# A change to a kernel

A Trainium2 kernel in Tile. Each change is traced through the code before it is run; then its result is given, and at the end why.

## The inputs

From the reference program:

~~~python
D_MODEL = 1024
BATCH = 1
SEQ = 2048
DEPTH = 1
DEC_BATCH = 8
DEC_SEQ = 8
PAST_LEN = 2048
PAGE_SIZE = 128
HEAD_DIM = 64
MIX_WIDTH = D_MODEL
A_W = MIX_WIDTH // 2
B_W = MIX_WIDTH - A_W
H_ATTN = A_W // HEAD_DIM
H_RWKV = B_W // HEAD_DIM
BRANCHES = ((128, 1), (512, 4), (2048, 16))
MAX_WINDOW = 2048
MAX_DIL = 16
Q_BLOCK = 128
NUM_BUCKETS = 32
MAX_DISTANCE = 2048
LORA_W = 64
LORA_A = 64
LORA_G = 160
N_SHIFT = 3 * B_W + LORA_W + LORA_A + LORA_G
N_IN = 3 * A_W + N_SHIFT
D_FF = 4 * D_MODEL
RMS_EPS = 1e-6
GN_EPS = 64e-5
NEG_INF = -1e30
kernel_name = 'hybrid_dilated_attn_rwkv7_step'
f32 = jnp.float32
_drawn_inputs = setup_inputs
def setup_inputs(seed: int = 0) -> dict:
    key = jax.random.key(seed)
    ks = jax.random.split(key, 32)
    L = DEPTH
    lw = min(MAX_WINDOW, PAST_LEN)
    nrm = lambda kk, shape, s: jax.random.normal(kk, shape, f32) * s
    return {
        'x_prompt': nrm(ks[0], (BATCH, SEQ, D_MODEL), 1.0),
        'x_sample': nrm(ks[1], (DEC_BATCH, DEC_SEQ, D_MODEL), 1.0),
        'cache_k_win': nrm(ks[2], (L, DEC_BATCH, lw, H_ATTN, HEAD_DIM), 1.0),
        'cache_v_win': nrm(ks[3], (L, DEC_BATCH, lw, H_ATTN, HEAD_DIM), 1.0),
        'state_wkv': nrm(ks[4], (L, DEC_BATCH, H_RWKV, HEAD_DIM, HEAD_DIM), 0.3),
        'state_shift': nrm(ks[5], (L, DEC_BATCH, N_SHIFT), 1.0),
        'bias_table': nrm(ks[6], (NUM_BUCKETS, H_ATTN), 0.5),
        'ln1_g': 1.0 + nrm(ks[7], (L, D_MODEL), 0.02),
        'w_in': nrm(ks[8], (L, D_MODEL, N_IN), D_MODEL ** -0.5),
        'q_norm_g': 1.0 + nrm(ks[9], (L, HEAD_DIM), 0.02),
        'k_norm_g': 1.0 + nrm(ks[10], (L, HEAD_DIM), 0.02),
        'mu_shift': jax.random.uniform(ks[11], (L, N_SHIFT), f32),
        'w0': jax.random.uniform(ks[12], (L, B_W), f32, -6.0, 1.0),
        'w_lora2': nrm(ks[13], (L, LORA_W, B_W), 0.1),
        'a0': nrm(ks[14], (L, B_W), 0.5),
        'a_lora2': nrm(ks[15], (L, LORA_A, B_W), 0.1),
        'g_lora2': nrm(ks[16], (L, LORA_G, B_W), LORA_G ** -0.5),
        'k_k': 0.85 + nrm(ks[17], (L, B_W), 0.05),
        'k_a': 1.0 + nrm(ks[18], (L, B_W), 0.05),
        'r_k': nrm(ks[19], (L, H_RWKV, HEAD_DIM), 0.1),
        'lnx_g': 1.0 + nrm(ks[20], (L, B_W), 0.02),
        'lnx_b': nrm(ks[21], (L, B_W), 0.02),
        'w_out': nrm(ks[22], (L, D_MODEL, D_MODEL), D_MODEL ** -0.5),
        'ln2_g': 1.0 + nrm(ks[23], (L, D_MODEL), 0.02),
        'w_mlp1': nrm(ks[24], (L, D_MODEL, D_FF), D_MODEL ** -0.5),
        'w_mlp2': nrm(ks[25], (L, D_FF, D_MODEL), D_FF ** -0.5),
    }
def setup_inputs(seed=0):
    import zlib
    import numpy as np
    out = dict(_drawn_inputs(seed))
    spreads = {}
    factors = {'q_norm_g': 154.715,
     'lnx_g': 21.77,
     'lnx_b': 23.059,
     'ln2_g': 9.632,
     'bias_table': 7.164,
     'r_k': 5.125}
    for name, (base, spread) in spreads.items():
        noise = np.random.default_rng([zlib.crc32(name.encode()), seed]).standard_normal(out[name].shape)
        drawn = base * np.exp(spread * noise) if base else spread * noise
        out[name] = __import__('jax').numpy.asarray(drawn.astype(out[name].dtype))
    for name, factor in factors.items():
        out[name] = (out[name] * factor).astype(out[name].dtype)
    return out
~~~

## The kernel

This version passes the check below. Parts that the changes do not touch are left out, as marked.

~~~python
from contextlib import ExitStack
import math
import numpy as np
import concourse.bass as bass
import concourse.tile as tile
from concourse import mybir
F32 = mybir.dt.float32
F32R = mybir.dt.float32r
AF = mybir.ActivationFunctionType
ALU = mybir.AluOpType
AX = mybir.AxisListType
PSUM = bass.MemoryType.PSUM
DRAM = bass.MemoryType.DRAM
P = 128
D = 1024
KT = D // P
T = 2048
NS = 64
NG = 4
GT = 512
UT = 256
C = 32
DECAY = math.exp(-0.5)
NEG = -1e30
def bc(ap, axis, n):
    a = ap.unsqueeze(axis)
    shape = list(a.shape)
    shape[axis] = n
    return a.broadcast_to(shape)
def host_inputs(inp):
# ... lines 31 to 47 left out
    def fm(a, n):
        z = np.zeros(n * P, np.float32)
        z[:a.size] = np.asarray(a).ravel()
        return f(z.reshape(n, P).T)
# ... lines 52 to 55 left out
    out["qkg"] = f(np.stack([np.tile(inp["q_norm_g"][0], 2), np.tile(inp["k_norm_g"][0], 2)], 1))
# ... lines 57 to 76 left out
    for ty in range(2):
# ... lines 78 to 83 left out
        for ty in range(2):
# ... lines 85 to 98 left out
def _bucket(dist):
    dist = np.maximum(dist, 0)
    large = 16 + (np.log(np.maximum(dist, 1) / 16) / math.log(2048 / 16) * 16).astype(np.int32)
    return np.where(dist < 16, dist, np.minimum(large, 31)).astype(np.int32)
BRANCH = ((128, 1), (512, 4), (2048, 16))
def _onehot():
    z = np.zeros((33, 3, 384), np.float32)
    for b, (w, d) in enumerate(BRANCH):
        for x in range(384):
            j = 255 - x
            if 0 <= j <= 128:
                z[_bucket(np.array(j * d)), b, x] = 1
            else:
                z[32, b, x] = NEG
    return z
def _sample_onehot():
    z = np.zeros((33, 3 * 528 + 1544), np.float32)
    def put(col, dist, d):
        j = dist // d
        if dist % d == 0 and 0 <= j <= 128:
            z[_bucket(np.array(dist)), col] = 1
        else:
            z[32, col] = NEG
# ... lines 122 to 127 left out
OUTS = {
# ... lines 129 to 137 left out
def build(tc, I, O, dbg=None, upto=9):
    nc = tc.nc
    ctx = ExitStack()
    with ctx:
        _build(ctx, tc, nc, I, O, dbg or {}, upto)
def _build(ctx, tc, nc, I, O, dbg, upto):
    V, S, PE, G = nc.vector, nc.scalar, nc.tensor, nc.gpsimd
    def stt(out, in0, scalar, in1, op0, op1):
        V.scalar_tensor_tensor(out=out, in0=in0, scalar=scalar, in1=in1, op0=op0, op1=op1)
    def tsc(out, in0, s1, s2, op0, op1):
        V.tensor_scalar(out, in0, s1, s2, op0, op1)
    def tt(out, a, b, op):
        V.tensor_tensor(out, a, b, op)
    def act(out, in_, func, bias=0.0, scale=1.0, **kw):
        S.activation(out, in_, func, bias=bias, scale=scale, **kw)
    def pool(**kw):
        if kw.get("space") is not DRAM:
            kw["reuse_waits"] = "tile"
        return tc.tile_pool(**kw)
# ... lines 157 to 159 left out
    ident = const.tile([P, P], F32, name="ident")
    ones = const.tile([P, P], F32, name="ones")
    G.memset(ones, 1.0)
    mhalf = const.tile([P, 32], F32, name="mhalf")
# ... lines 164 to 166 left out
    ln1 = c1.tile([P, KT], F32, name="ln1")
    def cload(name, shape=None, eng=nc.sync):
        t = c1.tile(list(I[name].shape) if shape is None else shape, F32, name="c_" + name)
        eng.dma_start(out=t, in_=I[name])
        return t
    qhD = dram.tile([4, P, T], F32, name="qhD")
    qlD = dram.tile([4, P, T], F32, name="qlD")
    khD = dram.tile([4, P, T], F32, name="khD")
    klD = dram.tile([4, P, T], F32, name="klD")
    vD = dram.tile([T, 512], F32, name="vD")
    vSD = dram.tile([NS, 512], F32, name="vSD")
    qSD = dram.tile([4, P, NS], F32, name="qSD")
    kSD = dram.tile([4, P, NS], F32, name="kSD")
    xsD = dram.tile([15, P, T + NS], F32, name="xsD")
    mixA = dram.tile([4, P, T + NS], F32, name="mixA")
    mixR = dram.tile([4, P, T + NS], F32, name="mixR")
    rw = ph1.enter_context(pool(name="rw", bufs=1))
    rw2 = ph1.enter_context(pool(name="rw2", bufs=2))
    rw3 = ph1.enter_context(pool(name="rw3", bufs=2))
    drw = ph1.enter_context(pool(name="drw", bufs=2, space=DRAM))
# ... lines 187 to 192 left out
    NZ = 3
    ND = 4
    zt = [rw.tile([P, 2, 4, 64], F32, name=f"z{i}") for i in range(NZ)]
    for z in zt:
        G.memset(z, 0.0)
    dt_ = [rw.tile([P, 2, 4, 64], F32, name=f"d{i}") for i in range(ND)]
    tz_ = [rw.tile([P, 2, 4, 4, C], F32, name=f"tz{i}") for i in range(2)]
    for z in tz_:
        G.memset(z, 0.0)
    def ms():
        return pms.tile([P, 512], F32, name="ms", tag="ms")
    def cs_():
        return pch.tile([P, 512], F32, name="cs", tag="cs")
    def pj():
        return ppj.tile([P, 512], F32, name="pj", tag="pj")
    def split(src, hi, lo):
        act(hi, src, AF.Copy)
        tt(lo, src, hi.bitcast(F32), ALU.subtract)
    def norm1(g):
        n = GT + NS if g == 0 else GT
        ntile = 5 if g == 0 else 4
        ssq2 = rw2.tile([P, 2, 5], F32, name="ssq")
        V.memset(ssq2, 1.0)
        ssq = ssq2
        if g == 0:
            xb = nt.tile([P, KT, GT + NS], F32, name="xb", tag="nl").rearrange("p k t -> p (k t)")
        for i in range(ntile):
# ... lines 220 to 226 left out
            for hf in range(2):
                xt = wp.tile([P, 512], F32, name="xt", tag="qn", bufs=3)
# ... lines 229 to 236 left out
        rst = rw2.tile([P, 5], F32, name="rst")
        G.tensor_tensor(rst, ssq, mhalf[:, 0:5], ALU.pow)
        rb = [pj(), pj()] if g == 0 else [pj()]
        for i in range(ntile):
            m = P if i < 4 else NS
            dg = rw2.tile([P, P], F32, name="dg")
            tsc(dg[:m, :m], ident[:m, :m], rst[:m, i:i + 1], None, ALU.mult, ALU.bypass)
            PE.matmul(rb[i // 4][:, (i % 4) * P:(i % 4) * P + m], ones[:m], dg[:m, :m], start=True, stop=True)
        nh = nt.tile([P, KT, GT + NS], F32R, name="nh")
        nl = nt.tile([P, KT, GT + NS], F32R, name="nl")
        for k in range(KT):
            xg = wp.tile([P, GT + NS], F32, name="xg", tag="xg", bufs=3)
# ... lines 249 to 254 left out
    def wpanel(src, m):
        sh = list(src.shape)
        wr = wp.tile(sh, F32, name="wr", tag="wr")
        nc.sync.dma_start(out=wr, in_=src)
        wh = wp.tile(sh, F32R, name="wh", tag="wh", bufs=5)
        wl = wp.tile(sh, F32R, name="wl", tag="wl", bufs=5)
        split(wr[:, :, :m], wh[:, :, :m], wl[:, :, :m])
        return wh, wl
    def rproj(g, j, nh, nl):
# ... lines 264 to 274 left out
        dst = wp.tile([P, GT + NS], F32, name="xst", tag="xg", bufs=3)
        for ps, (c0, n) in zip(pss_, chunks):
# ... lines 277 to 291 left out
    def lora_prep(xl, n):
        th = rw.tile([P, UT], F32, name="th", tag="t0")
        act(th[0:64, :n], xl[0:64, :n], AF.Tanh)
        sw = rw.tile([P, UT], F32R, name="sw")
        act(sw[0:64, :n], th[0:64, :n], AF.Copy)
        tt(sw[64:128, :n], th[0:64, :n], sw[0:64, :n].bitcast(F32), ALU.subtract)
        sa = rw.tile([P, UT], F32R, name="sa")
        act(sa[64:128, :n], xl[64:128, :n], AF.Copy)
        tt(sa[0:64, :n], xl[64:128, :n], sa[64:128, :n].bitcast(F32), ALU.subtract)
        return sw, sa
    def gate_prep(gt, x1, x2, n):
        sgh = rw.tile([P, UT], F32R, name="sgh", tag="t1")
        sgl = rw.tile([P, UT], F32R, name="sgl", tag="t2")
        sgt = rw.tile([96, UT], F32R, name="sgt", tag="t3")
        t = rw.tile([P, UT], F32, name="gt", tag="t0")
# ... lines 307 to 309 left out
        t2 = rw.tile([P, UT], F32, name="gt2", tag="t0")
# ... lines 311 to 323 left out
    def prep(st, p, n, r, k, v, sample):
        nch = n // C
        L1, BK, GC, qP, b1, gt, vsc = st["L1"], st["BK"], st["GC"], st["qP"], st["b1"], st["gt"], st["vsc"]
        sw, sa = st["lora"]
        c3 = lambda ap: ap.rearrange("p (c t) -> p c t", t=C)
# ... lines 329 to 332 left out
        t0 = rw.tile([P, UT], F32, name="t0", tag="t0")
# ... lines 334 to 338 left out
        Gm = rw.tile([P, 8, C + 1], F32, name="Gm", tag="Gm")
        G.memset(Gm[:, :nch, 0:1], 1.0)
        act(Gm[:, :nch, 1:], c3(t0[:, :n]), AF.Exp, scale=-DECAY)
        t1 = rw.tile([P, UT], F32, name="t1", tag="t1")
# ... lines 343 to 347 left out
        t2 = rw.tile([P, UT], F32, name="t2", tag="t2")
        act(t2[:, :n], za[:, :n], AF.Tanh, bias=a0h[:, p:p + 1], scale=0.5)
        t3 = rw.tile([P, UT], F32, name="t3", tag="t3")
        act(t3[:, :n], t2[:, :n], AF.Identity, bias=oka[:, p:p + 1], scale=hka[:, p:p + 1])
        tt(t3[:, :n], t3[:, :n], k, ALU.mult)
        tt(BK[:, p, :nch, C:], c3(t3[:, :n]), c3(t1[:, :n]), ALU.mult)
        stt(t1[:, :n], k, hkk[:, p:p + 1], t1[:, :n], ALU.mult, ALU.mult)
        stt(BK[:, p, :nch, :C], c3(t2[:, :n]), 1.0, c3(t1[:, :n]), ALU.add, ALU.mult)
        for ty, rr in ((0, slice(0, 64)), (1, slice(64, 128))):
            stt(L1[rr, ty, p, :nch, :C], c3(k)[rr], nkk[rr, p:p + 1], Gm[rr, :nch, :C], ALU.mult, ALU.mult)
            tt(L1[rr, ty, p, :nch, C:], c3(r)[rr], Gm[rr, :nch, 1:], ALU.mult)
        act(t2[:, :n], k, AF.Square, scale=kkv[:, p:p + 1])
        ssp = ms()
        for c in range(nch):
            PE.matmul(ssp[32 * p:32 * p + 32, c:c + nch + 1:nch], t2[:, c * C:(c + 1) * C], sel2, start=True, stop=True, tile_position=(0, 32 * p))
        tsc(qP[32 * p:32 * p + 32, :2 * nch], ssp[32 * p:32 * p + 32, :2 * nch], 1e-24, None, ALU.max, ALU.bypass)
# ... lines 364 to 376 left out
        vs = rw.tile([P, 2, P], F32, name="vs", bufs=2)
        act(vs[:, :n // P, :].rearrange("p i f -> p (i f)"), vt[:, :n], AF.Copy)
        nc.sync.dma_start(out=vsc[0:n].rearrange("(i q) f -> q i f", q=P)[:, :, ps_], in_=vs[:, :n // P, :])
    bvD = dram.tile([8, P, 3, 384], F32, name="bvD")
    NSV = 3 * 528 + 1544
    svD = dram.tile([8, 8, NSV], F32, name="svD")
    def bias_vectors():
        btab = c1.tile([33, 8], F32, name="btab")
        nc.sync.dma_start(out=btab, in_=I["btab"])
        bv1 = dram.tile([8, 3, 384], F32, name="bv1")
        def by_distance(src, n):
            oh = wp.tile([P, 512], F32, name="oh", tag="qn", bufs=3)
            nc.sync.dma_start(out=oh[:33, :n], in_=src)
            ps = pj()
            PE.matmul(ps[:8, :n], btab, oh[:33, :n], start=True, stop=True)
            sb = wp.tile([P, 512], F32, name="sb", tag="qn", bufs=3)
            act(sb[:8, :n], ps[:8, :n], AF.Copy)
            return sb
# ... lines 395 to 403 left out
    def new_unit():
        return dict(
            L1=rw2.tile([P, 2, 4, 8, 64], F32, name="L1"),
            BK=rw2.tile([P, 4, 8, 64], F32, name="BK"),
            GC=rw2.tile([P, 4, 8], F32, name="GC"),
            qP=rw2.tile([P, 16], F32, name="qP"),
            b1=rw2.tile([P, 4, UT], F32, name="b1"),
            gt=rw2.tile([P, 4, UT], F32, name="gt"),
            vsc=drw.tile([UT, 512], F32, name="vsc"),
        )
    def core(st, n, sample, g, fill):
        nch = n // C
        L1, BK, GC, qP, b1, gt, vsc = st["L1"], st["BK"], st["GC"], st["qP"], st["b1"], st["gt"], st["vsc"]
        np_ = 8 * nch
        V.reciprocal(qP[:, :2 * nch], qP[:, :2 * nch])
        qt = ms()
        PE.transpose(qt[:2 * nch, :P], qP[:, :2 * nch], ident)
        qts = rw2.tile([16, P], F32, name="qts")
        act(qts[:2 * nch], qt[:2 * nch, :P], AF.Copy)
        qd = drw.tile([16, P], F32, name="qd")
        nc.sync.dma_start(out=qd[:2 * nch], in_=qts[:2 * nch])
        qv = rw2.tile([P, C], F32, name="qv")
        nc.sync.dma_start(out=qv[:np_], in_=qd[:2 * nch].rearrange("a (p s) -> (a p) s", s=C))
        mtd = drw.tile([2, nch, 4, C, C], F32, name=f"mtd{nch}")
        for p in range(4):
            for h in range(nch // 8):
                ps = ms()
                for c in range(8):
                    cc = h * 8 + c
                    o = slice(c * 64, (c + 1) * 64)
                    PE.matmul(ps[64:128, o], BK[0:64, p, cc, :], L1[0:64, 0, p, cc, :], start=True, stop=True, tile_position=(0, 64))
                    PE.matmul(ps[0:64, o], BK[64:128, p, cc, :], L1[64:128, 1, p, cc, :], start=True, stop=True, tile_position=(64, 0))
                cs = slice(h * 8, h * 8 + 8)
                for ty, rr in ((0, slice(64, 128)), (1, slice(0, 64))):
                    tt(L1[rr, ty, p, cs, :], ps[rr, :].rearrange("p (c t) -> p c t", t=64), bc(cmask[rr], 1, 8), ALU.mult)
                fill(1)
            for ty, r0 in ((0, 64), (1, 0)):
                nc.sync.dma_start(out=mtd[ty, :, p].rearrange("c s t -> s c t"), in_=L1[r0:r0 + C, ty, p, :nch, :C])
        mt = rw.tile([P, C, C], F32, name="mt", tag="mt")
        nc.sync.dma_start(out=mt[:np_], in_=mtd.rearrange("y c p s t -> (y c p) s t"))
        for ty, r0 in ((0, 64), (1, 0)):
            G.memset(L1[r0:r0 + C, ty, :, :nch, :C], 0.0)
        def dprep(c, ci):
            tp = cs_()
            tpv = tp.rearrange("p (a f) -> p a f", a=4)
            for p in range(4):
                PE.transpose(tpv[:, p, :], BK[:, p, c:c + 2, :].rearrange("p c t -> p (c t)"), ident)
            de, do = dt_[ci % ND], dt_[(ci + 1) % ND]
            act(de[64:128, 0], tpv[0:64, :, 0:64], AF.Copy)
            act(de[0:64, 1], tpv[0:64, :, 64:128], AF.Copy)
            act(do[64:128, 0], tpv[64:128, :, 0:64], AF.Copy)
            act(do[0:64, 1], tpv[64:128, :, 64:128], AF.Copy)
        def vload(c, ci):
            z = zt[ci % NZ]
            vv = vsc[c * C:(c + 1) * C].rearrange("t (p f) -> t p f", p=4)
            nc.sync.dma_start(out=z[96:128, 0], in_=vv[:, :, 0:64])
            nc.sync.dma_start(out=z[32:64, 1], in_=vv[:, :, 64:128])
            if sample:
                nc.sync.dma_start(out=z[0:64, 0], in_=I["wkv0"][0:64, c])
                nc.sync.dma_start(out=z[64:128, 1], in_=I["wkv0"][64:128, c])
        ci0 = core.count
# ... lines 465 to 469 left out
        xt = mt
        tmp = rw.tile([P, 256], F32, name="itmp")
        L = 8 if sample else C
        for s in range(1, L - 1):
# ... lines 474 to 476 left out
            tt(xt[:np_, 0:s, s + 1:L], xt[:np_, 0:s, s + 1:L], tv, ALU.add)
            fill(1)
        V.memset(xt[:np_].rearrange("p a b -> p (a b)")[:, 0:C * C:C + 1], 1.0)
        xtd = drw.tile([2, nch, 4, C, C], F32, name=f"xtd{nch}")
        nc.sync.dma_start(out=xtd.rearrange("y c p s t -> (y c p) s t"), in_=xt[:np_])
        def tload(c, ci):
            tz = tz_[(ci // 4) % 2]
            for p in range(4):
                for ty in range(2):
                    nc.sync.dma_start(out=tz[32 * p:32 * p + 32, ty, p], in_=xtd[ty, c:c + 4, p].rearrange("c s t -> s c t"))
        tload(0, ci0)
        fill(7)
        def norm(c, yps):
            y8 = yps.rearrange("p c t f -> p (c t) f")
            mean = rw2.tile([P, 8], F32, name="mean")
            V.tensor_reduce(mean, y8, AX.X, ALU.add)
            tsc(mean, mean, 1.0 / 64, None, ALU.mult, ALU.bypass)
            yc = rw.tile([P, 8, 64], F32, name="yc", tag="w", bufs=3)
            tt(yc, y8, bc(mean, 2, 64), ALU.subtract)
            yield
            ysq = rw.tile([P, 8, 64], F32, name="ysq", tag="w", bufs=3)
            act(ysq, yc, AF.Square)
            yield
            var = rw2.tile([P, 8], F32, name="var")
            V.tensor_reduce(var, ysq, AX.X, ALU.add)
            tsc(var, var, 1.0 / 64, 64e-5, ALU.mult, ALU.add)
            rs = rw2.tile([P, 8], F32, name="rs")
            G.tensor_tensor(rs, var, mhalf[:, 0:8], ALU.pow)
            yield
            yield
            tt(yc, yc, bc(rs, 2, 64), ALU.mult)
            yield
            yt = cs_()
            ytv = yt.rearrange("p (h c t) -> p c h t", h=4, c=4)
            for i in range(4):
                PE.transpose(ytv[:, i], yc[:, 2 * i:2 * i + 2, :].rearrange("p a f -> p (a f)"), ident)
            mo = rw.tile([P, 4, P], F32, name="mo", tag="w", bufs=3)
            yield
            if sample:
                cs = slice((c - 3) * 8, (c + 1) * 8)
                for p in range(4):
                    y3 = yt[:, p * P:(p + 1) * P].rearrange("p (b i) -> p b i", i=C)[:, :, :8]
                    c8 = lambda ap: ap.rearrange("p (b i) -> p b i", i=8)
                    stt(c8(mo[:, p, :C]), y3, lxg[:, p:p + 1], c8(gt[:, p, cs]), ALU.mult, ALU.mult)
                tt(mo[:, :, :C], mo[:, :, :C], b1[:, :, cs], ALU.add)
                nc.sync.dma_start(out=mixR[:, :, T + (c - 3) * 8:T + (c + 1) * 8].rearrange("h p t -> p h t"), in_=mo[:, :, :C])
            else:
                cs = slice((c - 3) * C, (c + 1) * C)
                for p in range(4):
                    stt(mo[:, p, :], yt[:, p * P:(p + 1) * P], lxg[:, p:p + 1], gt[:, p, cs], ALU.mult, ALU.mult)
                tt(mo, mo, b1[:, :, cs], ALU.add)
                t0_ = g * UT + (c - 3) * C
                nc.sync.dma_start(out=mixR[:, :, t0_:t0_ + P].rearrange("h p t -> p h t"), in_=mo)
        pend = []
        def slot(n):
            for it in pend[:1]:
                if next(it, 0) == 0:
                    pend.remove(it)
            fill(n)
        yps = None
        for c in range(nch):
            ci = ci0 + c
            tz = tz_[(ci // 4) % 2]
            z, zn, d = zt[ci % NZ], zt[(ci + 1) % NZ], dt_[ci % ND]
            pu = pch.tile([P, 512], F32, name="pu")
            pa = pu[:, 0:128].rearrange("p (t f) -> p t f", t=2)
            ua = pu[:, 256:512].rearrange("p (h f) -> p h f", h=4)
            sp = pu[:, 0:256].rearrange("p (h f) -> p h f", h=4)
            for ty in range(2):
                for p in range(4):
                    PE.matmul(pa[32 * p:32 * p + 32, ty], L1[:, ty, p, c, :C], z[:, ty, p], start=True, stop=True, tile_position=(0, 32 * p))
            pq = rw2.tile([P, 2, 64], F32, name="pq")
            tt(pq, pa, bc(qP[:, :2 * nch].rearrange("p (t c) -> p t c", t=2)[:, :, c], 2, 64), ALU.mult)
            slot(1)
            for p in range(4):
                for ty, r0 in ((0, 64), (1, 0)):
                    PE.matmul(ua[r0:r0 + C, p], tz[:, ty, p, c % 4, :], pq[:, ty], start=True, stop=True, tile_position=(0, r0))
            act(z[64:96, 0], ua[64:96], AF.Copy)
            act(z[0:32, 1], ua[0:32], AF.Copy)
            if c % 2 == 0 and c + 2 < nch:
                dprep(c + 2, ci + 2)
            slot(1)
            for p in range(4):
                for ty, r0 in ((0, 0), (1, 64)):
                    PE.matmul(sp[r0:r0 + 64, p], d[:, ty, p], z[:, ty, p], start=True, stop=True, tile_position=(0, r0))
            if sample:
                so = rw.tile([P, 4, 64], F32, name="so", tag="w", bufs=3)
                tt(so, sp, bc(GC[:, :, c], 2, 64), ALU.mult)
                nc.sync.dma_start(out=O["o_wkvs"][c], in_=so)
            else:
                tt(zn[0:64, 0], sp[0:64], bc(GC[0:64, :, c], 2, 64), ALU.mult)
# ... lines 568 to 571 left out
            if c % 4 == 0:
                yps = pch.tile([P, 4, 2, 64], F32, name="yps")
            for ty in range(2):
                for p in range(4):
                    PE.matmul(yps[32 * p:32 * p + 32, c % 4, ty], L1[:, ty, p, c, C:], z[:, ty, p], start=True, stop=True, tile_position=(0, 32 * p))
            if c + 2 < nch:
                vload(c + 2, ci + 2)
            if c % 4 == 2 and c + 2 < nch:
                tload(c + 2, ci + 2)
            if c % 4 == 3:
                pend.append(norm(c, yps))
            slot(1)
        while pend:
            slot(1)
    core.count = 0
    def proj(g, nh, nl):
        for j in (12, 13, 14, 4, 0, 8, 5, 1, 9, 6, 2, 10, 7, 3, 11):
            rproj(g, j, nh, nl)
        return nh, nl
    def unit(g):
        st = new_unit()
        def load(j, tag):
            t = rw3.tile([P, UT], F32, name=tag, tag=tag)
            m = 32 if j == 14 else P
            nc.sync.dma_start(out=t[:m], in_=xsD[j, :m, g * UT:(g + 1) * UT])
            return t
# ... lines 598 to 604 left out
    def sample_unit():
# ... lines 606 to 608 left out
        def padded(j, tag):
            c = rw3.tile([P, NS], F32, name="xsc", bufs=2)
            nc.sync.dma_start(out=c, in_=xsD[j, :, T:])
            t = rw3.tile([P, UT], F32, name=tag, tag=tag)
            G.memset(t, 0.0)
            G.tensor_copy(pad(t), cmp_(c))
            return t
        st["lora"] = lora_prep(padded(12, "xr"), 256)
        x1 = rw3.tile([P, UT], F32, name="xk", tag="xk")
# ... lines 618 to 624 left out
    def qkv(g, nh, nl):
        ntile = 5 if g == 0 else 4
        for cp in range(6):
# ... lines 628 to 641 left out
            if cp >= 4:
                for i in range(ntile):
                    m = P if i < 4 else NS
                    vo = wp.tile([P, 256], F32, name="vo", tag="vo")
# ... lines 646 to 656 left out
            ss = wp.tile([P, 5, 4], F32, name="qss")
            qn = []
            for i in range(0, ntile, 2):
                t = wp.tile([P, 2, 256], F32, name="qn", tag="qn", bufs=3)
# ... lines 661 to 666 left out
            for i in range(0, ntile, 2):
                m, w = (P, 2) if i < 4 else (NS, 1)
                sq = wp.tile([P, 2, 256], F32, name="qsq", tag="xg", bufs=3)
# ... lines 670 to 672 left out
            rs = wp.tile([P, 5, 4], F32, name="qrs")
# ... lines 674 to 677 left out
            for pp in range(2):
# ... lines 679 to 683 left out
                hi = wp.tile([P, 512], F32R, name="qhi", tag="xg", bufs=3)
                act(hi, tp, AF.Copy, scale=gg)
                lo = wp.tile([P, 512], F32R, name="qlo", tag="xg", bufs=3)
# ... lines 687 to 690 left out
                if not isq:
                    ko = wp.tile([P, 512], F32, name="ko", tag="xg", bufs=3)
                    act(ko, tp, AF.Copy, scale=gg)
                    nc.sync.dma_start(out=O["o_kT"][p, :, g * GT:(g + 1) * GT], in_=ko)
            if g == 0:
# ... lines 696 to 700 left out
                qs_ = wp.tile([P, 2, NS], F32, name="qks", tag="vo")
# ... lines 702 to 706 left out
    def pump(it):
        def fill(n):
            for _ in range(n):
                next(it, None)
        return fill
# ... lines 712 to 714 left out
    mu1 = c1.tile([P, 15], F32, name="mu1")
    tsc(mu1, mu, -1.0, 1.0, ALU.mult, ALU.add)
    sho = c1.tile([P, 15, 9], F32, name="sho")
    V.memset(sho, 0.0)
    carry = sho[:, :, 8]
    pv = const.tile(list(I["pv"].shape), F32, name="c_pv")
# ... lines 721 to 724 left out
    cmask = cload("cmask")
    rmask = c1.tile([P, 256], mybir.dt.bfloat16, name="rmask")
    G.memset(rmask, 1.0)
    G.memset(rmask[:, 0:256:C], 0.0)
    w0h = c1.tile([P, 4], F32, name="w0h")
    tsc(w0h, pv[:, 0, :], 0.5, None, ALU.mult, ALU.bypass)
    a0h = c1.tile([P, 4], F32, name="a0h")
    tsc(a0h, pv[:, 1, :], 0.5, None, ALU.mult, ALU.bypass)
    hkk = c1.tile([P, 4], F32, name="hkk")
    tsc(hkk, pv[:, 2, :], 0.5, None, ALU.mult, ALU.bypass)
    nkk = c1.tile([P, 4], F32, name="nkk")
    tsc(nkk, pv[:, 2, :], -1.0, None, ALU.mult, ALU.bypass)
    hka = c1.tile([P, 4], F32, name="hka")
    tsc(hka, pv[:, 3, :], 0.5, None, ALU.mult, ALU.bypass)
    oka = c1.tile([P, 4], F32, name="oka")
    tsc(oka, pv[:, 3, :], -0.5, 1.0, ALU.mult, ALU.add)
    kkv, rkv_, lxg, lxb = pv[:, 2, :], pv[:, 4, :], pv[:, 5, :], pv[:, 6, :]
    gq = c1.tile([P, 1], F32, name="gq")
    tsc(gq, qkg[:, 0:1], 0.125, None, ALU.mult, ALU.bypass)
    gk = qkg[:, 1:2]
    lws = c1.tile([P, 512], F32R, name="lws")
    las = c1.tile([P, 512], F32R, name="las")
    lwl = c1.tile([P, 512], F32R, name="lwl")
    lgh = c1.tile([P, 512], F32R, name="lgh")
    lgl = c1.tile([P, 512], F32R, name="lgl")
    lgt = c1.tile([96, 512], F32R, name="lgt")
    a_ = wp.tile([P, 512], F32, name="lwa", tag="qn", bufs=3)
# ... lines 752 to 759 left out
    b_ = wp.tile([P, 512], F32, name="lgb", tag="qn", bufs=3)
# ... lines 761 to 763 left out
    b2 = wp.tile([P, 512], F32, name="lgb2", tag="qn", bufs=3)[:32]
# ... lines 765 to 769 left out
        for ty in range(2):
# ... lines 771 to 792 left out
    at = ph2.enter_context(pool(name="at", bufs=1))
# ... lines 794 to 798 left out
    def cols(ap, b, i, both):
        if b == 0:
            return ap[:, (i - both) * P:(i + 1) * P]
        if b == 1:
            g, q = i // 4, i % 4
            return ap[:, (g - both) * 512 + q:(g + 1) * 512:4]
        return ap[:, i:T:16]
    def evac(dst, src):
        evac.n += 1
        if evac.n % 2 == 0:
            act(dst, src, AF.Copy)
        else:
            V.tensor_copy(dst, src)
    evac.n = 0
    def kq_load(p):
        klo = kq.tile([P, T], F32R, name="klo", tag="kq")
        K = []
        for ty in range(2):
            rr = slice(ty * 64, ty * 64 + 64)
            kst = kq.tile([P, T], F32R, name=f"kst{ty}", tag="kq")
            qst = kq.tile([P, T], F32R, name=f"qst{ty}", tag="kq")
# ... lines 820 to 825 left out
    def bias_load(p, b):
        bts = []
        for ty in range(2):
            bt = ae.tile([P, 256], F32, name=f"bt{b}{ty}")
            nc.sync.dma_start(out=bt, in_=bass.AP(tensor=bvD.tensor, offset=bvD.offset + (2 * p + ty) * P * 1152 + b * 384 + 127, ap=[[1151, P], [1, 256]]))
            bts.append(bt)
        return bts
    def v_loads():
        for p in range(4):
            fs = slice(p * P, (p + 1) * P)
            for b in range(3):
                sv = vD.rearrange(("(i m) f -> m i f", "(g m q) f -> m g q f", "(m r) f -> m r f")[b], **({"m": P}, {"m": P, "q": 4}, {"r": 16})[b])
                for grp in range(4):
                    vt = ar.tile([P, 4, P], F32, name="vt", bufs=4)
                    nc.sync.dma_start(out=vt, in_=sv[:, grp, :, fs] if b == 1 else sv[:, grp * 4:grp * 4 + 4, fs])
                    yield vt
    vgen = v_loads()
    vq = []
    def next_v():
        while len(vq) < 3:
            v = next(vgen, None)
            if v is None:
                break
            vq.append(v)
        return vq.pop(0)
    def attention(p, pump, ahead):
        K, klo = ahead.pop(("kq", p))
        st = at.tile([P, 2, 3, 4, 2, 4], F32, name="st", bufs=2)
        ob = [at.tile([P, T], F32, name=f"ob{b}", bufs=2 if b == 0 else 1) for b in range(3)]
        for b in range(3):
# ... lines 856 to 862 left out
            for grp in range(4):
                vp, vt = vt, next_v()
                o = ppo.tile([P, 512], F32, name="o")
                for t2 in range(0, 4, 2 if b < 2 else 4):
# ... lines 867 to 869 left out
                    for ty in range(2):
                        kst, qst = K[ty]
                        rr = slice(ty * 64, ty * 64 + 64)
                        ps = psc.tile([P, 512], F32, name="sc")
                        e = ae.tile([P, 512], F32, name="e", bufs=4)
# ... lines 875 to 893 left out
                    for e, blocks in work:
                        pt = ppt.tile([P, 512], F32, name="pt")
                        pts = at.tile([P, 512], F32, name="pts", bufs=4)
# ... lines 897 to 915 left out
    def merge(p, ob, st):
        for ty in range(2):
# ... lines 918 to 921 left out
        sw = at.tile([P, 6, P], F32, name="sw")
        ps = pax.tile([P, 512], F32, name="ax", tag="ax")
# ... lines 924 to 935 left out
        ps = pax.tile([P, 512], F32, name="ax", tag="ax")
# ... lines 937 to 941 left out
        def nat(x, b):
            v = sw[:, 2 * b + x]
            return v if b == 0 else v.rearrange("c (q n) -> c n q", q=(0, 4, 16)[b])
        def alike(ap, b):
            return ap if b == 0 else ap.rearrange("c (n q) -> c n q", q=(0, 4, 16)[b])
        nall = at.tile([P, P], F32, name="nall")
# ... lines 948 to 950 left out
        sc = at.tile([P, 3, P], F32, name="scw")
# ... lines 952 to 955 left out
        dn = at.tile([P, P], F32, name="dn")
        dm = at.tile([P, P], F32, name="dm")
# ... lines 958 to 965 left out
        wh = at.tile([P, 2, 3, P], F32R, name="wh2", tag="sw")
        act(wh[:, 0], sc, AF.Copy)
        tt(wh[:, 1], sc, wh[:, 0].bitcast(F32), ALU.subtract)
        wD = dat.tile([6, 4, 8, P], F32, name="wD")
        for g in range(4):
            nc.sync.dma_start(out=wD[:, g].rearrange("a r n -> r a n"), in_=wh[32 * g:32 * g + 8].rearrange("p x b n -> p (x b) n").bitcast(F32))
        wr = at.tile([16, 3, 512], F32R, name="wrow")
# ... lines 973 to 976 left out
        for g in range(4):
            cs = slice(g * 512, (g + 1) * 512)
            for b in range(3):
                ps = pax.tile([P, 512], F32, name="ax", tag="ax")
# ... lines 981 to 990 left out
    wsel = at.tile([16, 4, P], F32R, name="wsel")
    wsel0 = at.tile([16, 4, P], F32, name="wsel0", tag="pts", bufs=4)
    nc.sync.dma_start(out=wsel0, in_=I["wsel"])
    act(wsel, wsel0, AF.Copy)
    mcon = at.tile([P, 300], F32, name="mcon")
# ... lines 996 to 998 left out
    zst = at.tile([P, 2, 4, 4, 32], F32, name="zst")
    G.memset(zst, 0.0)
    mv2 = at.tile([P, 2, 2, 4, 4, 8], F32, name="mv2")
    sbias = sat.tile([P, 136 + 520 + 1288], F32, name="sbias")
# ... lines 1003 to 1005 left out
        r0 = 32 * (h // 2) + 8 * (h % 2)
# ... lines 1007 to 1012 left out
    qSs = sat.tile([P, 4, NS], F32, name="qSs", tag="pts", bufs=2)
    nc.sync.dma_start(out=qSs, in_=qSD.rearrange("h p t -> p h t"))
    kSs = sat.tile([P, 4, NS], F32, name="kSs")
    nc.sync.dma_start(out=kSs, in_=kSD.rearrange("h p t -> p h t"))
    qbd = sat.tile([P, 8, 4, 32], F32, name="qbd")
    G.memset(qbd, 0.0)
    for ty in range(2):
        rr = slice(ty * 64, ty * 64 + 64)
        for p in range(4):
            G.tensor_copy(qbd[rr, :, p, ty * 8:ty * 8 + 8], qSs[rr, p].rearrange("p (b i) -> p b i", i=8))
    attS = sat.tile([P, 4, NS], F32, name="attS")
    def sample_attention(b):
        pr = sat.tile([P, 136 + 520 + 1288], F32, name="pr")
        p1, p4, p16 = pr[:, 0:136], pr[:, 136:656], pr[:, 656:]
        nm = sat.tile([P, 3], F32, name="snm", bufs=2)
        dn = sat.tile([P, 3], F32, name="sdn", bufs=2)
        runs = (
            (0, 512, ((0, p1, sb1, 384, 0, 128), (1, p4, sb4, 0, 0, 512), (2, p16, sb16, 0, 0, 512))),
            (512, 512, ((2, p16, sb16, 0, 520, 512),)),
            (1024, 256, ((2, p16, sb16, 0, 1032, 256),)),
        )
        new = ((0, p1, sb1, 256, 128, 8), (1, p4, sb4, 256, 512, 8), (2, p16, sb16, 256, 512, 8))
        seen = set()
        for k0, n, parts in runs:
            ps = psc.tile([P, 512], F32, name="sc")
            for p in range(4):
                kt = sat.tile([P, 512], F32, name="kt", bufs=4)
# ... lines 1040 to 1050 left out
        al = sat.tile([P, 1], F32, name="sal", bufs=2)
        V.tensor_reduce(al, nm, AX.X, ALU.min)
        w = sat.tile([P, 3], F32, name="sw3", bufs=2)
# ... lines 1054 to 1063 left out
        o = pax.tile([P, 512], F32, name="ax", tag="ax")
        blocks = [(i * P, P, i) for i in range(4)] + [(520 + i * P, P, 4 + i) for i in range(6)] + [(512, 8, None)]
        for q0 in range(0, 11, 4):
            bl = blocks[q0:q0 + 4]
            pt = ppt.tile([P, 512], F32, name="pt")
            pts = sat.tile([P, 512], F32, name="pts", bufs=2)
# ... lines 1070 to 1077 left out
            for y, (c0, n, kb) in enumerate(bl):
                if kb is None:
                    vt = sat.tile([P, 512], F32, name="vSs", tag="vtS", bufs=3)[:8]
                    nc.sync.dma_start(out=vt, in_=vSD[b * 8:b * 8 + 8])
                else:
                    vt = sat.tile([P, 512], F32, name="vtS", bufs=3)
# ... lines 1084 to 1087 left out
        os_ = sat.tile([P, P], F32, name="os")
        act(os_, o[:, :P], AF.Copy)
        yield
        tp = ppt.tile([P, 512], F32, name="pt")
        PE.transpose(tp[:, :P], os_, ident)
        for ty in range(2):
# ... lines 1094 to 1096 left out
    def late(n):
        for _ in range(n):
            yield
    def chain(*its):
        for it in its:
            yield from it
# ... lines 1103 to 1105 left out
        def pump():
            for it, n in zip(streams, (2, 2)):
                for _ in range(n):
                    next(it, None)
# ... lines 1110 to 1122 left out
    NT = T + NS
# ... lines 1124 to 1127 left out
    h = hp.tile([P, KT, NT], F32, name="h")
    ln2 = hp.tile([P, KT], F32, name="ln2")
    nc.sync.dma_start(out=ln2, in_=I["ln2"])
    ssq = [hp.tile([P, 9], F32, name=f"ssq{i}") for i in range(2)]
    rst = [hp.tile([P, 9], F32, name=f"rst{i}") for i in range(2)]
    for t in ssq:
        V.memset(t, 1.0)
    def mpanel(src):
        wr = mw.tile([P, 4, P], F32, name="wr", tag="wr", bufs=4)
        nc.sync.dma_start(out=wr, in_=src)
        wh = mw.tile([P, 4, P], F32R, name="wh", tag="wh", bufs=4)
        wl = mw.tile([P, 4, P], F32R, name="wl", tag="wl", bufs=4)
        split(wr, wh, wl)
        return wh, wl
    def square_sums(i, ps):
        c0 = i * P if i < 9 else 1088 + (i - 9) * P
        m = NS if i == 8 else P
        sa = mw.tile([P, 4, P], F32, name="sq", tag="mt2")
        sb = mw.tile([P, 4, P], F32, name="sq", tag="mt2")
# ... lines 1147 to 1157 left out
    with pool(name="wo", bufs=1) as wo, pool(name="wo2", bufs=2) as wo2, pool(name="pwo", bufs=5, space=PSUM) as pwo, pool(name="pst", bufs=1, space=PSUM) as pst:
        woh = wo.tile([P, KT, D], F32R, name="woh")
        wol = wo.tile([P, KT, D], F32R, name="wol")
        order = (4, 5, 6, 7, 0, 1, 2, 3)
        for k in order:
            for o in range(0, D, 512):
                wr = wo2.tile([P, 512], F32, name="wor", bufs=3)
# ... lines 1165 to 1169 left out
        for n in (424, 422, 422, 422, 422):
            mh = wo2.tile([P, KT, 424], F32R, name="mh", bufs=1)
            ml = wo2.tile([P, KT, 424], F32R, name="ml", bufs=1)
            for k in order:
                src = (mixA if k < 4 else mixR)[k % 4]
                mr = wo2.tile([P, 424], F32, name="mr", bufs=3)
# ... lines 1176 to 1181 left out
            for o in range(KT):
                xt = wo2.tile([P, 424], F32, name="xr3")
                nc.sync.dma_start(out=xt[:, :n], in_=I["xh"][:, o, c0:c0 + n])
                ps = pwo.tile([P, 512], F32, name="pwo")
# ... lines 1186 to 1192 left out
            while tile_ < 17 and ends[tile_] <= c0 < NT:
                square_sums(tile_, pst.tile([P, 512], F32, name="pst"))
                tile_ += 1
    with pool(name="mm", bufs=1) as mm, pool(name="pm1", bufs=4, space=PSUM) as pm1, pool(name="pm2", bufs=4, space=PSUM) as pm2:
        def normed(half):
            base, ns = halves[half]
            nh_ = sum(ns)
            mh = mm.tile([P, KT, 1088], F32R, name="mmh")
            ml = mm.tile([P, KT, 1088], F32R, name="mml")
            nb = (nh_ + P - 1) // P
            step = 3 if half == 0 else 4
            for i0 in range(0, nb, step):
                rb = pm1.tile([P, 512], F32, name="pm1")
                n = 0
                for i in range(i0, min(nb, i0 + step)):
                    m = min(P, nh_ - i * P)
                    dg = mw.tile([P, P], F32, name="dg2")
# ... lines 1210 to 1212 left out
                for k in range(KT):
                    t = mw.tile([P, 512], F32, name="mt2")
# ... lines 1215 to 1219 left out
        while tile_ < 17:
            square_sums(tile_, pm2.tile([P, 512], F32, name="pm2"))
            tile_ += 1
        for half, (base, ns) in enumerate(halves):
            mh, ml = nxt
            offs = [sum(ns[:i]) for i in range(len(ns))]
            for fc in range(8):
                hs = []
                for f in range(4):
                    fh = mm.tile([P, 1088], F32R, name="fh", bufs=4)
                    fl = mm.tile([P, 1088], F32R, name="fl", bufs=4)
                    pss = [pm1.tile([P, 512], F32, name="pm1") for _ in ns]
# ... lines 1232 to 1239 left out
                    for ps, c0, n in zip(pss, offs, ns):
                        r = mw.tile([P, 512], F32, name="rl", tag="rl")
# ... lines 1242 to 1247 left out
                for o in range(KT):
                    wh, wl = mpanel(I["w2"][fc, o])
                    for c0, n in zip(offs, ns):
                        ps = pm2.tile([P, 512], F32, name="pm2")
# ... lines 1252 to 1261 left out
def kernel(**inputs):
    import concourse.bacc as bacc
    from concourse.bass_utils import run_bass_kernel_spmd
    host = host_inputs({k: np.asarray(v) for k, v in inputs.items()})
    nc = bacc.Bacc("TRN2", target_bir_lowering=False, num_devices=1)
    I = {n: nc.dram_tensor("in_" + n, a.shape, mybir.dt.from_np(a.dtype), kind="ExternalInput").ap() for n, a in host.items()}
    O = {n: nc.dram_tensor("out_" + n, sh, F32, kind="ExternalOutput").ap() for n, sh in OUTS.items()}
    with tile.TileContext(nc, schedule_with_timeline_sim=True) as tc:
        build(tc, I, O)
    r = run_bass_kernel_spmd(nc, [{"in_" + n: a for n, a in host.items()}], core_ids=[0])
    return outputs({n: np.asarray(r.results[0]["out_" + n]) for n in OUTS})
# ... lines 1273 to 1292 left out
~~~

## The check

Each version is built for the chip and then run in the instruction-level simulator with its race detector on. The run must end, and the outputs must be finite and agree with the reference within bounds. A version can fail by a data race, a semaphore race, a deadlock, NaN or inf, wrong values, a read of memory that it has not written, or a refusal by the build. The simulator fills memory that was never written with NaN and refuses most reads of bytes that still belong to an earlier tile. Tile gives a tile its slot at its first write; tiles of one tag take their slots in the order in which the code first writes them, while other ready work may be reordered; a deadlock over slots is found when the kernel is built.

## Change 1, to the kernel above

~~~diff
--- before.py
+++ after.py
@@ -196,9 +196,6 @@
     for z in zt:
         G.memset(z, 0.0)
     dt_ = [rw.tile([P, 2, 4, 64], F32, name=f"d{i}") for i in range(ND)]
-    tz_ = [rw.tile([P, 2, 4, 4, C], F32, name=f"tz{i}") for i in range(2)]
-    for z in tz_:
-        G.memset(z, 0.0)
     def ms():
         return pms.tile([P, 512], F32, name="ms", tag="ms")
     def cs_():
@@ -239,7 +236,7 @@
         rb = [pj(), pj()] if g == 0 else [pj()]
         for i in range(ntile):
             m = P if i < 4 else NS
-            dg = rw2.tile([P, P], F32, name="dg")
+            dg = rw2.tile([P, P], F32, name="dg", bufs=1)
             tsc(dg[:m, :m], ident[:m, :m], rst[:m, i:i + 1], None, ALU.mult, ALU.bypass)
             PE.matmul(rb[i // 4][:, (i % 4) * P:(i % 4) * P + m], ones[:m], dg[:m, :m], start=True, stop=True)
         nh = nt.tile([P, KT, GT + NS], F32R, name="nh")
@@ -354,8 +351,8 @@
         stt(t1[:, :n], k, hkk[:, p:p + 1], t1[:, :n], ALU.mult, ALU.mult)
         stt(BK[:, p, :nch, :C], c3(t2[:, :n]), 1.0, c3(t1[:, :n]), ALU.add, ALU.mult)
         for ty, rr in ((0, slice(0, 64)), (1, slice(64, 128))):
-            stt(L1[rr, ty, p, :nch, :C], c3(k)[rr], nkk[rr, p:p + 1], Gm[rr, :nch, :C], ALU.mult, ALU.mult)
-            tt(L1[rr, ty, p, :nch, C:], c3(r)[rr], Gm[rr, :nch, 1:], ALU.mult)
+            stt(L1[rr, 0, ty, :, p], c3(k)[rr], nkk[rr, p:p + 1], Gm[rr, :nch, :C], ALU.mult, ALU.mult)
+            tt(L1[rr, 1, ty, :, p], c3(r)[rr], Gm[rr, :nch, 1:], ALU.mult)
         act(t2[:, :n], k, AF.Square, scale=kkv[:, p:p + 1])
         ssp = ms()
         for c in range(nch):
@@ -403,7 +400,7 @@
                 nc.sync.dma_start(out=svD[:, i, c:c + n], in_=sb[:8, :n])
     def new_unit():
         return dict(
-            L1=rw2.tile([P, 2, 4, 8, 64], F32, name="L1"),
+            L1=rw2.tile([P, 2, 2, 8, 4, C], F32, name="L1"),
             BK=rw2.tile([P, 4, 8, 64], F32, name="BK"),
             GC=rw2.tile([P, 4, 8], F32, name="GC"),
             qP=rw2.tile([P, 16], F32, name="qP"),
@@ -418,31 +415,34 @@
         V.reciprocal(qP[:, :2 * nch], qP[:, :2 * nch])
         qt = ms()
         PE.transpose(qt[:2 * nch, :P], qP[:, :2 * nch], ident)
-        qts = rw2.tile([16, P], F32, name="qts")
+        qts = rw.tile([16, P], F32, name="qts")
         act(qts[:2 * nch], qt[:2 * nch, :P], AF.Copy)
         qd = drw.tile([16, P], F32, name="qd")
         nc.sync.dma_start(out=qd[:2 * nch], in_=qts[:2 * nch])
         qv = rw2.tile([P, C], F32, name="qv")
         nc.sync.dma_start(out=qv[:np_], in_=qd[:2 * nch].rearrange("a (p s) -> (a p) s", s=C))
-        mtd = drw.tile([2, nch, 4, C, C], F32, name=f"mtd{nch}")
+        mtd = drw.tile([2, 8, 4, C, C], F32, name="mtd")
         for p in range(4):
-            for h in range(nch // 8):
-                ps = ms()
-                for c in range(8):
-                    cc = h * 8 + c
-                    o = slice(c * 64, (c + 1) * 64)
-                    PE.matmul(ps[64:128, o], BK[0:64, p, cc, :], L1[0:64, 0, p, cc, :], start=True, stop=True, tile_position=(0, 64))
-                    PE.matmul(ps[0:64, o], BK[64:128, p, cc, :], L1[64:128, 1, p, cc, :], start=True, stop=True, tile_position=(64, 0))
-                cs = slice(h * 8, h * 8 + 8)
-                for ty, rr in ((0, slice(64, 128)), (1, slice(0, 64))):
-                    tt(L1[rr, ty, p, cs, :], ps[rr, :].rearrange("p (c t) -> p c t", t=64), bc(cmask[rr], 1, 8), ALU.mult)
-                fill(1)
+            ps = ms()
+            for c in range(8):
+                o = slice(c * 64, (c + 1) * 64)
+                PE.matmul(ps[64:128, o], BK[0:64, p, c, :], L1[0:64, :, 0, c, p, :], start=True, stop=True, tile_position=(0, 64))
+                PE.matmul(ps[0:64, o], BK[64:128, p, c, :], L1[64:128, :, 1, c, p, :], start=True, stop=True, tile_position=(64, 0))
+            for ty, rr in ((0, slice(64, 128)), (1, slice(0, 64))):
+                tt(L1[rr, :, ty, :, p], ps[rr, :].rearrange("p (c a t) -> p a c t", t=C, a=2), bc(cmask[rr].rearrange("p (a t) -> p a t", a=2), 2, 8), ALU.mult)
+            fill(1)
             for ty, r0 in ((0, 64), (1, 0)):
-                nc.sync.dma_start(out=mtd[ty, :, p].rearrange("c s t -> s c t"), in_=L1[r0:r0 + C, ty, p, :nch, :C])
+                nc.sync.dma_start(out=mtd[ty, :, p].rearrange("c s t -> s c t"), in_=L1[r0:r0 + C, 0, ty, :, p])
         mt = rw.tile([P, C, C], F32, name="mt", tag="mt")
         nc.sync.dma_start(out=mt[:np_], in_=mtd.rearrange("y c p s t -> (y c p) s t"))
         for ty, r0 in ((0, 64), (1, 0)):
-            G.memset(L1[r0:r0 + C, ty, :, :nch, :C], 0.0)
+            G.memset(L1[r0:r0 + C, 0, ty], 0.0)
+        aT = rw.tile([P, 8, 2, P], F32, name="aT")
+        for c in range(0, 8, 2):
+            ps = ms()
+            for i in range(4):
+                PE.transpose(ps[:, i * P:(i + 1) * P], L1[:, 0, i % 2, c + i // 2].rearrange("p a t -> p (a t)"), ident)
+            act(aT[:, c:c + 2].rearrange("p c y m -> p (c y m)"), ps, AF.Copy)
         def dprep(c, ci):
             tp = cs_()
             tpv = tp.rearrange("p (a f) -> p a f", a=4)
@@ -477,14 +477,19 @@
             tt(xt[:np_, 0:s, s + 1:L], xt[:np_, 0:s, s + 1:L], tv, ALU.add)
             fill(1)
         V.memset(xt[:np_].rearrange("p a b -> p (a b)")[:, 0:C * C:C + 1], 1.0)
-        xtd = drw.tile([2, nch, 4, C, C], F32, name=f"xtd{nch}")
+        tt(xt[:np_], xt[:np_], bc(qv[:np_], 2, C), ALU.mult)
+        xtd = drw.tile([2, 8, 4, C, C], F32, name="xtd")
         nc.sync.dma_start(out=xtd.rearrange("y c p s t -> (y c p) s t"), in_=xt[:np_])
-        def tload(c, ci):
-            tz = tz_[(ci // 4) % 2]
-            for p in range(4):
-                for ty in range(2):
-                    nc.sync.dma_start(out=tz[32 * p:32 * p + 32, ty, p], in_=xtd[ty, c:c + 4, p].rearrange("c s t -> s c t"))
-        tload(0, ci0)
+        tw = rw.tile([P, 2, 8, C], F32, name="tw")
+        nc.sync.dma_start(out=tw.rearrange("p y c t -> p (y c) t"), in_=xtd.rearrange("y c p s t -> (p s) (y c) t"))
+        for c in range(0, 8, 2):
+            ps = ms()
+            for i in range(4):
+                for p in range(4):
+                    rr = slice(32 * p, 32 * p + 32)
+                    o = (i * 4 + p) * C
+                    PE.matmul(ps[:, o:o + C], aT[rr, c + i // 2, i % 2], tw[rr, i % 2, c + i // 2], start=True, stop=True, tile_position=(32 * p, 0))
+            act(L1[:, 0, :, c:c + 2].rearrange("p y c a t -> p c y (a t)"), ps.rearrange("p (c y m) -> p c y m", c=2, y=2), AF.Copy)
         fill(7)
         def norm(c, yps):
             y8 = yps.rearrange("p c t f -> p (c t) f")
@@ -536,21 +541,14 @@
         yps = None
         for c in range(nch):
             ci = ci0 + c
-            tz = tz_[(ci // 4) % 2]
             z, zn, d = zt[ci % NZ], zt[(ci + 1) % NZ], dt_[ci % ND]
             pu = pch.tile([P, 512], F32, name="pu")
-            pa = pu[:, 0:128].rearrange("p (t f) -> p t f", t=2)
             ua = pu[:, 256:512].rearrange("p (h f) -> p h f", h=4)
             sp = pu[:, 0:256].rearrange("p (h f) -> p h f", h=4)
-            for ty in range(2):
-                for p in range(4):
-                    PE.matmul(pa[32 * p:32 * p + 32, ty], L1[:, ty, p, c, :C], z[:, ty, p], start=True, stop=True, tile_position=(0, 32 * p))
-            pq = rw2.tile([P, 2, 64], F32, name="pq")
-            tt(pq, pa, bc(qP[:, :2 * nch].rearrange("p (t c) -> p t c", t=2)[:, :, c], 2, 64), ALU.mult)
-            slot(1)
             for p in range(4):
                 for ty, r0 in ((0, 64), (1, 0)):
-                    PE.matmul(ua[r0:r0 + C, p], tz[:, ty, p, c % 4, :], pq[:, ty], start=True, stop=True, tile_position=(0, r0))
+                    PE.matmul(ua[r0:r0 + C, p], L1[:, 0, ty, c, p], z[:, ty, p], start=True, stop=True, tile_position=(0, r0))
+            slot(1)
             act(z[64:96, 0], ua[64:96], AF.Copy)
             act(z[0:32, 1], ua[0:32], AF.Copy)
             if c % 2 == 0 and c + 2 < nch:
@@ -573,11 +571,9 @@
                 yps = pch.tile([P, 4, 2, 64], F32, name="yps")
             for ty in range(2):
                 for p in range(4):
-                    PE.matmul(yps[32 * p:32 * p + 32, c % 4, ty], L1[:, ty, p, c, C:], z[:, ty, p], start=True, stop=True, tile_position=(0, 32 * p))
+                    PE.matmul(yps[32 * p:32 * p + 32, c % 4, ty], L1[:, 1, ty, c, p], z[:, ty, p], start=True, stop=True, tile_position=(0, 32 * p))
             if c + 2 < nch:
                 vload(c + 2, ci + 2)
-            if c % 4 == 2 and c + 2 < nch:
-                tload(c + 2, ci + 2)
             if c % 4 == 3:
                 pend.append(norm(c, yps))
             slot(1)
~~~

### Trace

1. The hunks, in order.
- `tz_` (two zeroed SBUF tiles) is removed.
- `dg` goes to `bufs=1`.
- `prep` writes `L1` under new indices.
- `L1` becomes `[P, 2, 2, 8, 4, C]`: half a, ty, chunk c, p, t.
- `core` head: `qts` moves to `rw`; `mtd` is fixed at 8 chunks; the mask matmuls, `tt`, DMA and memset are re-indexed; new tile `aT` is filled by transposes through `ms()`.
- `xt` is scaled by `qv`; `tload` is removed; new tile `tw`; new matmuls with `tile_position=(32 * p, 0)` into `ms()`; the result is copied over `L1[:, 0]`.
- Chunk loop: `pa` and `pq` are removed; `ua` comes from `L1[:, 0, ty, c, p]` and `z`; `slot(1)` moves after it.
- `yps` reads `L1[:, 1, ty, c, p]`; the `tload` call is removed.

2. SBUF space, bytes per partition. Added: `aT` 8·2·128·4 = 8192 and `tw` 2·8·32·4 = 2048, together 10240. Removed: `tz_` 2·4096 = 8192, `pq` 2·512 = 1024, one `dg` slot 512, one `qts` slot 512, together 10240. `L1` is 2·2·8·4·32·4 = 16384, the same as 2·4·8·64·4 before. The net change is zero.

3. Do the single slots deadlock? `dg` i is written by `tsc` and read only by the next `PE.matmul`; `dg` i+1 waits for that matmul, which needs nothing later. `qts` is written by `act` and read by the DMA to `qd` on the next line. Each new `ps = ms()` is drained by its own `act` before the next is first written. No cycle forms.

4. Is `nch` always 8, as `L1[rr, 0, ty, :, p]` and `range(8)` assume? `UT = 256` and `C = 32` give 8, and the sample unit passes 256 to `lora_prep`. The calls to `prep` and `core` and lines 465–469, 474–476 and 568–571 are left out. With `nch = 8`, `np_ = 64 = 2·8·4`, which matches `(y c p)` of `mtd` and `xtd`.

5. Mask stage. The moving operand `L1[0:64, :, 0, c, p, :]` is `[64, 2, 32]`, 64 columns in the order (a, t), as the old 64-wide row was. Chunk c lands in columns 64c..64c+63: 0..63 for c=0, 448..511 for c=7. The view `"p (c a t) -> p a c t"` is `[64, 2, 8, 32]`, `L1[rr, :, ty, :, p]` has the same shape, and `bc(..., 2, 8)` inserts the c axis at position 2. The `tt` has one PSUM input. The two matmuls come from row tiles 0 and 64, but they write partitions 64:128 and 0:64, so they share no quadrant.

6. Is `L1[:, 0]` fully written before the transposes read all 128 partitions? For ty=0, rows 0:64 come from `prep`'s `stt`, rows 64:128 from the mask `tt` for all four p, and `G.memset(L1[r0:r0 + C, 0, ty], 0.0)` then zeroes 64:96. For ty=1, `prep` writes 64:128, the `tt` writes 0:64 and 0:32 is zeroed. The memset and the `mtd` DMA name the same tile, so Tile puts the memset after the DMA's read. Every byte has a writer.

7. `aT`. For c=0, i=0..3 transposes (ty, chunk) = (0,0), (1,0), (0,1), (1,1) into columns 0, 128, 256, 384. `aT[:, c:c + 2]` flattened as `(c y m)` has that same order. For c=6 it covers chunks 6 and 7. Partition 32p+s of `aT[:, c, y]` holds column s of head group p over the 128 rows k. These are full-array transposes, each overwriting its own columns.

8. The algebra. Old: `pa[s] = Σk L1[k,s]·z[k]`, `pq[s] = q[s]·pa[s]`, `ua[t] = Σs xt[s,t]·pq[s]`. New: `W[k,t] = Σs aT[s,k]·xt[s,t]·q[s]`, then `ua[t] = Σk W[k,t]·z[k]`, the same sum regrouped. `qP` column is ty·8+c (`c:c + nch + 1:nch`), so `qv` has partition (ty c p) and free index s, and `bc(qv[:np_], 2, C)` scales row s of `xt`. `qv` is written by the DMA from `qd` earlier in `core`. `tw` takes `(p s)` as partitions and `(y c)` as free; both groups are adjacent dims of `xtd`, with 128-byte runs. The final `act` reads `ps` as `(c y m)` with m = (p t), and `o = (i * 4 + p) * C` gives i = 2·dc + y. The indices agree.

9. The new matmuls, one trip by hand (c=0, one `ps`, which is `[P, 512]` fp32, one 2 KiB bank):
- i=0, p=0: operands on partitions 0:32, tile (0,0), output `ps[:, 0:32]`.
- i=0, p=1: partitions 32:64, tile (32,0), `ps[:, 32:64]`.
- i=0, p=2: tile (64,0), `ps[:, 64:96]`; p=3: tile (96,0), `ps[:, 96:128]`.
- i=1, p=0: tile (0,0) again, `ps[:, 128:160]`.
- i=3, p=3: tile (96,0), `ps[:, 480:512]`.

The operands are legal: the row position equals the start partition of `aT[rr]` and `tw[rr]`, K=32, M=128, N=32. Each matmul has `start=True`, which clears bits and not data, and nothing accumulates, so the written-bits do no harm.

10. Are those sixteen writes kept apart in the bank? The stationary operand has 128 columns, so every output covers partitions 0:128, all four quadrants. Neighbours on TensorE always differ in row tile and share bank and quadrant. The Trainium skill, "TensorE: Matmul & The Clock Gate", states that matmuls start and end in program order, but that matmuls in distinct row groups run concurrently, a few nanoseconds apart. Order of completion therefore does not exclude overlap. The Trainium skill, "PSUM — Partial Sum Buffer", states that different row tiles may not access one bank at the same time, that software has to synchronise them, that disjoint columns still collide, and that such a pair raised the collision error from four fp32 columns upward; here there are 32. Tile gives two TensorE instructions queue order only. The loop body holds only the `PE.matmul`: the p=1 matmul reads nothing that p=0 writes, no other engine touches `ps` until the `act`, and all four p share one `ps = ms()`. No wait stands between p=0 and p=1. This is a bank conflict built into the loop, met in the first `core` call.

11. The chunk loop. `ua[r0:r0 + C, p]` uses K=128 with column tiles 64 and 0, all at row tile 0, so the rule of step 10 does not touch it. `z[:, ty, p]` is zeroed at the start. Its stale rows 64:96 (ty=0) meet rows of W that are zero, since the memset rows of step 6 become zero columns of `aT`. The removed `tload` and `pq` take with them only waits on `tz_`, `pq` and `pa`. The wait on the inverse now passes through `tw`, `ps` and the `act` into `L1[:, 0]`. There are still three `slot(1)` calls per chunk. The moved one lies between the `ua` matmuls and their copies, and `norm` writes `cs_()` and reads `yps`, not `pu`.

12. Weighing. Space, slots, initialisation, index order and algebra all close on printed lines. One fault stays open: the four row tiles of `PE.matmul(ps[:, o:o + C], aT[rr, ...], tw[rr, ...], tile_position=(32 * p, 0))` write one bank in the same quadrants with no ordering beyond the queue. It lies in the instruction stream on every schedule and comes before any output could be compared. A refusal at build time is possible but rests on nothing printed. The forecast is a failure by a PSUM bank conflict, reported as a data race.

Verdict before the run: it fails with a data race (chance of passing: 20 in 100).

### Result

The version failed with a data race.

~~~text
PsumBankConflict: PSUM bank conflict (core 0): PE WRITE(ms_2051) and the earlier PE WRITE(ms_2051) both use PSUM bank 1, partitions 0-31, and nothing orders them: the earlier instruction is PE instruction #1025 and engine PE is only synchronized with PE instructions through #1012. PSUM collision: two Tensor Engine matmuls from different row tiles (stationary operands at SBUF partitions 0 and 32, tiling mode 32x128) write the same PSUM bank quadrant (partitions 0-127 and 0-127) without ordering. The PE array runs different row tiles of one tiling mode concurrently; on trn2 this is NRT error 1004 (PSUM_COLLISION) at 4 or more fp32 columns per matmul and silently wrong sums at 1-2 columns.
Prior Instruction I-2052 :  PE Matmult wait:S[Activation_49]>=226 out=[dt.float32@ms_2051_set:[[512, 128], [1, 32]]] in=[dt.float32@tw_2049_set:[[512, 32], [1, 32]], dt.float32@aT_1989_set:[[2048, 32], [1, 128]]] start_tensor_calc=True stop_tensor_calc=True tile_size=(32, 128) tile_position=(0, 0) 
Current Instruction I-2053 :  PE Matmult out=[dt.float32@ms_2051_set+32:[[512, 128], [1, 32]]] in=[dt.float32@tw_2049_set+16384:[[512, 32], [1, 32]], dt.float32@aT_1989_set+65536:[[2048, 32], [1, 128]]] start_tensor_calc=True stop_tensor_calc=True tile_size=(32, 128) tile_position=(32, 0) 
~~~

## Trying a fix

Step 10 found this. The two writes of `ms_2051`, I-2052 at `tile_position=(0, 0)` and I-2053 at `(32, 0)`, are its p=0 and p=1 matmuls, in PSUM bank 1; TensorE is synchronized only through #1012. Each row tile can get its own PSUM tile, which 8·2·32 = 512 columns exactly fill.

~~~diff
--- before.py
+++ after.py
@@ -483,12 +483,12 @@
         tw = rw.tile([P, 2, 8, C], F32, name="tw")
         nc.sync.dma_start(out=tw.rearrange("p y c t -> p (y c) t"), in_=xtd.rearrange("y c p s t -> (p s) (y c) t"))
-        for c in range(0, 8, 2):
+        for p in range(4):
             ps = ms()
-            for i in range(4):
-                for p in range(4):
-                    rr = slice(32 * p, 32 * p + 32)
-                    o = (i * 4 + p) * C
-                    PE.matmul(ps[:, o:o + C], aT[rr, c + i // 2, i % 2], tw[rr, i % 2, c + i // 2], start=True, stop=True, tile_position=(32 * p, 0))
-            act(L1[:, 0, :, c:c + 2].rearrange("p y c a t -> p c y (a t)"), ps.rearrange("p (c y m) -> p c y m", c=2, y=2), AF.Copy)
+            rr = slice(32 * p, 32 * p + 32)
+            for y in range(2):
+                for c in range(8):
+                    o = (y * 8 + c) * C
+                    PE.matmul(ps[:, o:o + C], aT[rr, c, y], tw[rr, y, c], start=True, stop=True, tile_position=(32 * p, 0))
+            act(L1[:, 0, :, :, p], ps.rearrange("p (y c t) -> p y c t", y=2, c=8), AF.Copy)
         fill(7)
         def norm(c, yps):
~~~

Each `ps` is now written from one row tile only. Live tiles occupy different banks, and a reused slot waits for the `act` that drained it, so no two row tiles meet. The count stays at 64 matmuls and four copies, with no added space. The copy matches `[P, 2, 8, 32]` on both sides. The left-out inverse lines and numerical bounds remain the main risk, a modest one, since steps 5 to 8 close the indices and algebra. Chance of passing: 84 in 100.

The patched version passed the check.

The pass confirms that the conflict is gone and that no second fault shows in the simulator; the patched version was not run on a chip. The patch cures the fault and keeps the whole change. One dependence changes: the copy for one head group covers all eight chunks, so the entries of chunk 0 are complete only after all four copies, where one copy per chunk pair sufficed before.

## Why change 1 failed

The deciding rule: two row tiles of one tiling mode may not write one bank and quadrant without synchronisation, even in disjoint columns. The message and the Trainium skill, "PSUM — Partial Sum Buffer", agree on it, and both give error 1004 from 4 fp32 columns; these have 32, so a chip would be harmed too (not run).

Before the change, the mask matmuls from row tiles 0 and 64 shared no quadrant, and the printed matmuls of the chunk loop all stood at row tile 0.

The trace in hindsight. Steps 9 and 10 decided it: they named the p=0 and p=1 pair by the true cause. The added and removed byte counts of step 2, and its net change of zero, recount correctly.

Step 11 is false in "only waits on `tz_`, `pq` and `pa`": the removed `tt(pq, ...)` also read `qP`, and `tload` read `xtd`. Both are harmless.

Step 4 (`nch` = 8), step 8 (the inverse loop on `xt`) and the count of three `slot(1)` calls in step 11 rested partly on left-out lines. The patched version keeps the 8-chunk `xtd`, the single load of `tw` and the `qv` scaling, and it passed, which supports steps 4 and 8 in the simulator. The first result settles the doubt of step 12: the build did not refuse. The trace named no second fault, and the run of the patched version showed none.

To carry over. When a change adds matmuls whose `tile_position` row differs from one to the next, list the bank and the partition quadrants each one writes. If two row tiles of one tiling mode share both and no wait or drain lies between them, disjoint columns and queue order do not protect them.
